# A change to a kernel

A Trainium2 kernel in Tile for eight cores. Each change is traced through the code before it is run; then its result is given, and at the end why.

## The inputs

From the reference program:

~~~python
D_MODEL = 1024
BATCH = 1
SEQ = 256
DEPTH = 2
N_A_LAYERS = DEPTH // 2
N_B_LAYERS = DEPTH - N_A_LAYERS
HEAD_DIM = 64
N_HEADS = D_MODEL // HEAD_DIM
DECAY_LORA = 64
AAA_LORA = 64
GATE_LORA = 160
N_SHIFT_MIX = 6
GN_EPS = 64e-5
RMS_EPS = 1e-6
SB_BLOCK = 128
N_GROUPS = 4
EXPERTS_PER_GROUP = 4
N_EXPERTS = N_GROUPS * EXPERTS_PER_GROUP
TOP_K_INNER = 2
D_EXPERT = 256
kernel_name = "yoco_rwkv7_stickbreak_hmoe"
_drawn_inputs = setup_float32
def setup_float32(seed: int = 0) -> dict:
    key = jax.random.key(0)
    ks = iter(jax.random.split(key, 48))
    C, H, N = D_MODEL, N_HEADS, HEAD_DIM
    nA, nB = N_A_LAYERS, N_B_LAYERS
    G, E, NE, F = N_GROUPS, EXPERTS_PER_GROUP, N_EXPERTS, D_EXPERT
    def nrm(shape, scale):
        return jax.random.normal(next(ks), shape, jnp.float32) * scale
    def unif(shape, lo, hi):
        return jax.random.uniform(next(ks), shape, jnp.float32, lo, hi)
    return {
        "x": nrm((BATCH, SEQ, C), 1.0),
        "norm_mix": 1.0 + nrm((DEPTH, C), 0.02),
        "norm_ffn": 1.0 + nrm((DEPTH, C), 0.02),
        "norm_kv": 1.0 + nrm((C,), 0.02),
        "norm_final": 1.0 + nrm((C,), 0.02),
        "rw_mix": unif((nA, N_SHIFT_MIX, C), 0.0, 1.0),
        "rw_w_rkv": nrm((nA, 3, C, C), C ** -0.5),
        "rw_w0": unif((nA, C), -5.0, -1.0),
        "rw_w1": nrm((nA, C, DECAY_LORA), C ** -0.5),
        "rw_w2": nrm((nA, DECAY_LORA, C), 0.1 * DECAY_LORA ** -0.5),
        "rw_a0": nrm((nA, C), 0.1),
        "rw_a1": nrm((nA, C, AAA_LORA), C ** -0.5),
        "rw_a2": nrm((nA, AAA_LORA, C), 0.1 * AAA_LORA ** -0.5),
        "rw_g1": nrm((nA, C, GATE_LORA), C ** -0.5),
        "rw_g2": nrm((nA, GATE_LORA, C), GATE_LORA ** -0.5),
        "rw_k_k": 0.85 + nrm((nA, C), 0.05),
        "rw_k_a": 1.0 + nrm((nA, C), 0.05),
        "rw_r_k": nrm((nA, H, N), 0.1),
        "rw_lnx_w": 1.0 + nrm((nA, C), 0.02),
        "rw_lnx_b": nrm((nA, C), 0.02),
        "rw_w_out": nrm((nA, C, C), C ** -0.5),
        "w_kv": nrm((C, 2 * C), C ** -0.5),
        "sb_w_q": nrm((nB, C, C), C ** -0.5),
        "sb_w_out": nrm((nB, C, C), C ** -0.5),
        "moe_w_group": nrm((DEPTH, C, G), C ** -0.5),
        "moe_b_group": nrm((DEPTH, G), 0.01),
        "moe_w_inner": nrm((DEPTH, C, G, E), C ** -0.5),
        "moe_b_inner": nrm((DEPTH, G, E), 0.01),
        "moe_w_gate": nrm((DEPTH, NE, C, F), C ** -0.5),
        "moe_w_up": nrm((DEPTH, NE, C, F), C ** -0.5),
        "moe_w_down": nrm((DEPTH, NE, F, C), F ** -0.5),
    }
def setup_float32(seed=0):
    import zlib
    import numpy as np
    out = dict(_drawn_inputs(seed))
    spreads = {}
    factors = {'norm_kv': 3.517,
     'norm_final': 8.281,
     'rw_w1': 6.683,
     'rw_w2': 6.596,
     'rw_lnx_w': 2.965,
     'rw_lnx_b': 2.845,
     'moe_b_group': 3.046,
     'moe_b_inner': 7.629}
    for name, (base, spread) in spreads.items():
        noise = np.random.default_rng([zlib.crc32(name.encode()), seed]).standard_normal(out[name].shape)
        drawn = base * np.exp(spread * noise) if base else spread * noise
        out[name] = __import__('jax').numpy.asarray(drawn.astype(out[name].dtype))
    for name, factor in factors.items():
        out[name] = (out[name] * factor).astype(out[name].dtype)
    return out
def setup_inputs():
    return {k: jnp.asarray(v).astype(jnp.bfloat16) for k, v in setup_float32(0).items()}
~~~

## The kernel

This version passes the check below. Parts that the changes do not touch are left out, as marked.

~~~python
import math
import numpy as np
import ml_dtypes
import concourse.bass as bass
from concourse import mybir
BF = mybir.dt.bfloat16
F32 = mybir.dt.float32
U8 = mybir.dt.uint8
HF = mybir.dt.float16
AF = mybir.ActivationFunctionType
OP = mybir.AluOpType
AX = mybir.AxisListType
ET = mybir.EngineType
G8 = [list(range(8))]
ALL = ("core_a", "core_b", "hbm")
GRP = ("core_a", "core_b")
TAB_E = "exp_and_others"
TAB_L = "natural_log_exp_and_others"
def input_shard_spec():
    return {
        "rw_w_rkv": (None, None, None, ALL),
        "rw_w0": (None, ALL),
# ... lines 23 to 38 left out
def kernel(tc, ins, outs):
# ... lines 40 to 43 left out
    with tc.sbuf_pool(name="sb", bufs=1) as sb, tc.psum_pool(name="ps", bufs=1) as psp, \
            tc.manual_schedule(engines={ET.Activation, ET.PE, ET.DVE, ET.SP}):
        rw = tc.alloc_tile_pool(name="rw", bufs=1)
        cur = [sb]
        def T(shape, name, dt=BF):
            return cur[0].tile(shape, dt, name=name)
        turn = [0]
        def PS(dt=F32, k=None):
            if k is None:
                k = turn[0] % 8
                turn[0] += 1
            return psp.tile([128, 512 if dt == F32 else 1024], dt, name="bank%d" % k, tag="bank%d" % k)
        act.preload_act_table_set(TAB_L)
        P = np.arange(128)[:, None]
# ... lines 58 to 60 left out
        LV = (1, 2, 4, 8, 16, 32, 64)
# ... lines 62 to 81 left out
        xt = rw.tile([128, 2, 1024], BF, name="xt")
# ... lines 83 to 92 left out
        w1 = rw.tile([128, 8, 64], BF, name="w1")
        a1 = rw.tile([128, 8, 64], BF, name="a1")
        g1 = rw.tile([128, 8, 160], BF, name="g1")
        wrkv = rw.tile([128, 3, 8, 128], BF, name="wrkv")
        def load_rkv(n):
            sp.dma_start(out=wrkv[:, n], in_=ins["rw_w_rkv"][0, n].rearrange("(p j) n -> p j n", j=8))
# ... lines 99 to 111 left out
        cut = T([128, 5 * 128], "cut", U8)
# ... lines 113 to 123 left out
        gffn = T([128, 2, 8], "gffn")
        sp.dma_start(out=gffn[:], in_=ins["norm_ffn"].rearrange("l (p j) -> p l j", j=8))
        wo = [T([128, 1024], "wo0"), T([128, 1024], "wo1")]
# ... lines 127 to 142 left out
        def load_moe(l, es=range(4), down=True):
            for e in es:
                sp.dma_start(out=wgate[:, l, e], in_=ins["moe_w_gate"][l, e].rearrange("(p j) f -> p j f", j=8))
                sp.dma_start(out=wup[:, l, e], in_=ins["moe_w_up"][l, e].rearrange("(p j) f -> p j f", j=8))
            if down:
                sp.dma_start(out=wdn[:, l], in_=ins["moe_w_down"][l].rearrange("e f c -> f e c"))
# ... lines 149 to 157 left out
        def C(n):
            o, w = where[n]
            return cbt[:, o:o + w]
        ident, bdh, bd64, ones1k = C("ident"), C("bdh"), C("bd64"), C("ones1k")
        ntri, mbias = C("ntri"), C("mbias")
        identh, cmat = ch[:, 0:128], ch[:, 128:256]
        m3 = cut[:, 256:640].rearrange("p (a s) -> p a s", a=3)
        mab = cut[:, 0:256].rearrange("p (a s) -> p a s", a=2)
        eps_rms, eps_gn = cf[:, 0:1], cf[:, 1:2]
# ... lines 167 to 172 left out
        identf = T([128, 128], "identf", F32)
        pool.tensor_copy(identf[:], identh)
        def v2(ap):
            return ap.rearrange("p (t s) -> p t s", t=2)
# ... lines 177 to 192 left out
        for m in LV:
# ... lines 194 to 198 left out
            else:
                pool.memset(Zs[m][:], 0.0)
        def dummy(bank, n, k=512):
            for _ in range(n):
                pe.matmul(bank[:, 0:k], lhsT=warm[:, 0:128], rhs=warm[:, 0:k], start=True, stop=True)
# ... lines 204 to 227 left out
        def tbank(j):
            b, o = place[j]
            return bt[b][:, o * 256:(o + 1) * 256]
# ... lines 231 to 247 left out
        def bmix(n, w):
            return mixv[:, n, :].unsqueeze(2).to_broadcast([128, 8, w])
# ... lines 250 to 254 left out
        for a, b in ((0, 2), (2, 4), (4, 6), (6, 8)):
            dve.tensor_tensor(xx[:, a:b, 1:256], hn[:, a:b, 0:255], hn[:, a:b, 1:256], OP.subtract)
        def mix_r(js):
            for j in js:
                act.activation(wrq[:, 0, j, :], wrkv[:, 0, j, :], AF.Copy, scale=mixf[:, 0, j:j + 1])
        mix_r(range(5))
        def mul_g(js):
            for j in js:
                act.activation(xg[:, j, :], xx[:, j, :], AF.Copy, scale=mixf[:, 5, j:j + 1])
# ... lines 264 to 270 left out
        def mm_hn(out, w):
            return [lambda j=j: pe.matmul(out, lhsT=w[:, j], rhs=hn[:, j, :], start=(j == 0), stop=False, skip_group_check=True) for j in range(8)]
        def mm_xx(out, w):
            return [lambda j=j: pe.matmul(out, lhsT=w[:, j], rhs=xx[:, j, :], start=False, stop=(j == 7), skip_group_check=True) for j in range(8)]
        def run(l, n=None):
            for _ in range(len(l) if n is None else min(n, len(l))):
                l.pop(0)()
        def flat(ap):
            return ap.rearrange("p j m c -> p j (m c)")
        pk, pwa, pr = PS(k=4), PS(k=5), PS(k=6)
        for j in range(5, 8):
            dve.tensor_scalar(wrq[:, 0, j, :], wrkv[:, 0, j, :], mixf[:, 0, j:j + 1], None, OP.mult)
        def make_xg(js):
            for j in js:
                dve.scalar_tensor_tensor(xg[:, j, :], xx[:, j, :], mixf[:, 5, j:j + 1], hn[:, j, :], OP.mult, OP.add)
# ... lines 286 to 327 left out
        tha = T([128, 256], "tha", F32)
        act.activation(tha[:], pzb[:, 0:256], AF.Tanh, bias=cvf[:, 8:9], scale=0.5)
        run(mm_xx(pr[:, 0:256], wrq[:, 0]))
        mv_ = mm_hn(pv[:, 0:256], wrkv[:, 2]) + mm_xx(pv[:, 0:256], wrq[:, 2])
        run(mv_, 1)
        bb = T([128, 256], "bb", F32)
        def half(t):
            return slice(t * 128, (t + 1) * 128)
        def norm_k(t):
            dve.tensor_tensor(kh[:, half(t)], kh[:, half(t)], prn[:, half(t)], OP.mult)
        def make_bb(t):
            dve.scalar_tensor_tensor(bb[:, half(t)], tha[:, half(t)], 1.0, kh[:, half(t)], OP.add, OP.mult)
        for t in range(2):
# ... lines 341 to 343 left out
            dve.tensor_tensor(cbias[:, t, :], cz[:, t, 64:65].to_broadcast([128, 2]), cf[:, 2:4], OP.mult)
            act.activation(E1[:, t, 0:129], cz[:, t, 0:129], AF.Exp, scale=-C0, bias=cbias[:, t, 0:1])
            act.activation(E2[:, t, 0:129], cz[:, t, 0:129], AF.Exp, scale=C0, bias=cbias[:, t, 1:2])
        norm_k(1)
        make_bb(0)
# ... lines 349 to 352 left out
        KT = T([128, 2, 128], "KT")
        AR = T([128, 2, 2, 128], "AR")
        BT = T([128, 2, 128], "BT")
# ... lines 356 to 374 left out
        def chunk_mats(t, h):
            hs = slice(64 * h, 64 * h + 64)
            b = pMr[t][h] = PS(k=(0, 4, 3, 6)[2 * t + h])
            pe.matmul(b[:, 0:128], lhsT=BT[hs, t, :], rhs=AR[hs, t, 1, :], start=True, stop=True)
            pe.matmul(b[:, 128:384], lhsT=KT[hs, t, :], rhs=AR[hs, t].rearrange("p a s -> p (a s)"), start=True, stop=True)
        def chunk_evac(t, h, half):
            p = pMr[t][h][:, 0:384].rearrange("p (a s) -> p a s", a=3)
            if half == 0:
                dve.copy_predicated(MMr[:, t, h, 1], m3[:, 1], p[:, 1])
            else:
                dve.copy_predicated(MMr[:, t, h, 0::2], m3[:, 0::2], p[:, 0::2])
        pW, pWt = [PS(k=5), PS(k=2)], [PS(k=1), PS(k=7)]
        def W_(t, h):
            return pW[t][:, h * 128:(h + 1) * 128]
        def Wt_(t, h):
            return pWt[t][:, h * 128:(h + 1) * 128]
        def ev(ap, m):
            return ap.rearrange("p h (q u c) -> p h q u c", u=2, c=m)[:, :, :, 0, :]
        def ev1(ap, m):
            return ap.rearrange("p (q u c) -> p q u c", u=2, c=m)[:, :, 0, :]
        for t in range(2):
            for h in range(2):
                pe.matmul(W_(t, h), lhsT=MMab[:, t, h, :], rhs=ident, start=(h == 0), stop=False, skip_group_check=True)
            for h in range(2):
                pe.matmul(Wt_(t, h), lhsT=ident, rhs=MMab[:, t, h, :], start=(h == 0), stop=False, skip_group_check=True)
            if t == 0:
                run(mv_, 2)
        wr = sb.tile([128, 2, 8, 20], BF, name="wr")
        pool.tensor_copy(wr[:, :, :, 0:4], wg_[:].rearrange("p l (j g) -> p l j g", g=4))
        pool.tensor_copy(wr[:, :, :, 4:20], wi_[:].rearrange("p l (j g) -> p l j g", g=16))
        Vc = T([128, 2, 128], "Vc", HF)
        ABK = T([128, 3, 128], "ABK")
        AMV = T([128, 2, 2, 128], "AMV")
# ... lines 408 to 413 left out
        h0 = sb.tile([128, 8, 32], F32, name="h0")
        WT = T([128, 2, 2, 128], "WT")
        def sig(i, step):
            np_ = (128, 32)[i]
            o = eg[0:np_, i, :]
            if step == 0:
                act.activation(o, pg[i][0:np_, 0:256], AF.Exp, scale=-1.0)
            elif step == 1:
                act.activation(o, o, AF.Ln, bias=1.0)
            else:
                act.activation((sg1, sg2)[i][:], o, AF.Exp, scale=-1.0)
        def gap(li, t):
# ... lines 426 to 454 left out
            if (li, t) == (4, 0):
                chunk_evac(0, 1, 0)
                pg[0] = PS(k=0)
                lg.extend(mm_g(pg[0][:, 0:256], 0, 128))
                run(lg, 2)
            if (li, t) == (4, 1):
# ... lines 461 to 463 left out
            if (li, t) == (5, 0):
                ptr[0] = PS(BF, k=4)
                pe.transpose(ptr[0][:, 0:128], AR[:, 1, 0, :], ident)
                pe.transpose(ptr[0][:, 128:256], BT[:, 0, :], ident)
                pe.transpose(ptr[0][:, 256:384], KT[:, 0, :], ident)
                run(lg, 2)
            if (li, t) == (5, 1):
# ... lines 471 to 475 left out
            if (li, t) == (6, 1):
# ... lines 477 to 480 left out
                pg[1] = PS(k=2)
                lg.extend(mm_g(pg[1][0:32, 0:256], 128, 160))
                run(lg, 4)
                pmv[0] = PS(k=0)
# ... lines 485 to 494 left out
        def pmv_mm(t):
            for h in range(2):
                q = 2 * t + h
                pe.matmul(pmv[0][:, q * 64:(q + 1) * 64], lhsT=MMr[:, t, h, 1, :], rhs=Vc[:, t, h * 64:h * 64 + 64], start=True, stop=True)
        def mm_g(out, a, b):
            return [lambda j=j: pe.matmul(out, lhsT=g1[:, j, a:b], rhs=xg[:, j, :], start=(j == 0), stop=(j == 7), skip_group_check=True) for j in range(8)]
        for li, m in enumerate(LV):
            nb = 64 // m
            Z = Zs[m]
            wt = MMab if m == 1 else WT
            for t in range(2):
                wv_ = ev(pW[t][:, 0:256].rearrange("p (h s) -> p h s", h=2), m)
                dve.tensor_tensor(ev(Z[:, t], m), wv_, C("lvm%d" % m).rearrange("p (q c) -> p q c", c=m).unsqueeze(1).to_broadcast([128, 2, nb, m]), OP.mult)
                for h in range(2):
                    pe.matmul(Wt_(t, h), lhsT=Z[:, t, h, :], rhs=wt[:, t, h, :], start=False, stop=False, skip_group_check=True)
                if m == 64:
                    for h in range(2):
                        pe.matmul(Wt_(t, h), lhsT=ident, rhs=ident, start=False, stop=True, skip_group_check=True)
                else:
                    for h in range(2):
                        pe.matmul(ev1(W_(t, h), m), lhsT=wt[:, t, h, :], rhs=ev(Z[:, t], m)[:, h], start=False, stop=False, skip_group_check=True)
                act.copy(WT[:, t], pWt[t][:, 0:256].rearrange("p (h s) -> p h s", h=2))
                gap(li, t)
        px, px1, pst = PS(k=5), PS(k=7), PS(k=4)
        XU = T([128, 2, 2, 128], "XU")
# ... lines 520 to 528 left out
        for h in range(2):
            hs = slice(64 * h, 64 * h + 64)
            pe.matmul(pst[hs, 0:64], lhsT=ABK[:, 2, hs], rhs=Vc[:, 0, hs], start=True, stop=False)
        for h in range(2):
            hs = slice(64 * h, 64 * h + 64)
            pe.matmul(pst[hs, 0:64], lhsT=ABK[:, 1, hs], rhs=XU[:, 0, h, 64:128], start=False, stop=True)
        for h in range(2):
            hs = slice(64 * h, 64 * h + 64)
# ... lines 537 to 542 left out
        YR = T([128, 128], "YR")
        dve.tensor_tensor(YR[:], pyr[:, 0:128], AR[:, 1, 1, :], OP.add)
        py = [PS(k=6), PS(k=5)]
        for t in range(2):
            for h in range(2):
                hs = slice(64 * h, 64 * h + 64)
                o = py[t][hs, 0:128]
                pe.matmul(o, lhsT=Vc[:, t, hs], rhs=MMr[:, t, h, 2, :], start=True, stop=False, skip_group_check=True)
                pe.matmul(o, lhsT=XU[:, t, h, 64:128], rhs=MMr[:, t, h, 0, :], start=False, stop=(t == 0), skip_group_check=True)
        pgs = PS(k=2)
        pe.matmul(pgs[:, 0:256], lhsT=g2a[:], rhs=sg1[:], start=True, stop=False)
        pe.matmul(py[1][:, 0:128], lhsT=S1[:], rhs=YR[:], start=False, stop=True, skip_group_check=True)
        wbk = PS(k=1)
        ysq = T([128, 2, 128], "ysq")
# ... lines 557 to 560 left out
        yg = sb.tile([128, 8, 32], HF, name="yg")
        sig(1, 2)
        act.activation(ysq[:, 0], py[0][:, 0:128], AF.Square)
        act.activation(ysq[:, 1], py[1][:, 0:128], AF.Square)
        pe.matmul(pgs[:, 0:256], lhsT=g2b[:], rhs=sg2[:], start=False, stop=True)
        for t in range(2):
            pe.matmul(pvr[t][:, 0:128], lhsT=bd64, rhs=ysq[:, t], start=True, stop=True)
        for t in range(2):
            act.activation(rg[:, t], pvr[t][:, 0:128], AF.Ln, bias=eps_gn)
        for t in range(2):
            act.activation(rg[:, t], rg[:, t], AF.Exp, scale=-0.5)
# ... lines 572 to 578 left out
        for t in range(2):
            dve.tensor_tensor(yg[:, 4 * t:4 * t + 4], y1[:, t].rearrange("p (s f) -> p s f", s=4),
                              qg[:, t * 128:(t + 1) * 128].rearrange("p (s f) -> p s f", s=4), OP.add)
        pxo = PS(BF, k=3)
        for j in range(8):
            pe.transpose(pxo[:, j * 32:(j + 1) * 32], xo[:].rearrange("p (q j) -> p j q", j=8)[:, j, :], ident[0:32, 0:32])
        act.copy(h0[:], pxo[:, 0:256].rearrange("p (j t) -> p j t", j=8))
        dummy(wbk, 4)
        rw.release()
        cur[0] = mp = tc.alloc_tile_pool(name="mp", bufs=1, reuse_waits="tile")
        id32 = ident[0:32, 0:32]
        class Phase:
            def __init__(self, *outs_, stream=None):
                self.cm = tc.collective(replica_groups=G8, shared_outs=[o[:] for o in outs_], sems=len(outs_))
                self.cc = self.cm.__enter__()
                self.sems = iter(self.cc.sems)
            def send(self, o, i, **kw):
                s = next(self.sems)
                self.cc.wait_inc(s, self.cc.remote_dma_broadcast_einops(o, i, remote_sem=s, **kw), acquire=[o])
            def gather(self, o, i):
                self.send(o, i, repeat="R p f -> S p R f")
            def scatter(self, o, i):
                self.send(o, i, rearrange="R p S f -> S p R f")
            def close(self):
                self.cm.__exit__(None, None, None)
        def pieces(dt):
            return (0, 4), (4, 8)
        def reduce_rows(ph, rc, partial, h, name, dt, fill, after):
            cut = pieces(dt)
            pout = [T([128, 8, hi - lo, 32], "pout%d%s" % (lo, name), dt) for lo, hi in cut]
            pd = {}
            def evac(j):
                i = int(j >= cut[1][0])
                src = pd[j][:, 0:256].rearrange("p (s t) -> p s t", s=8)
                if j % 2 == 0:
                    dve.tensor_copy(pout[i][:, :, j - cut[i][0], :], src)
                else:
                    act.copy(pout[i][:, :, j - cut[i][0], :], src)
                if j == cut[i][1] - 1:
                    ph.scatter(rc[i][:], pout[i][:].rearrange("p s j t -> p s (j t)"))
            partial(pd, evac)
            pr_ = [PS(), PS()]
            for i, (lo, hi) in enumerate(cut):
                pe.matmul(pr_[i][:, 0:32 * (hi - lo)], lhsT=identf[:], rhs=h[:, lo:hi, :].rearrange("p j t -> p (j t)"),
                          start=True, stop=False, skip_group_check=True)
            wb = PS()
            rows, rest = [], []
            for i, (lo, hi) in enumerate(cut):
                dummy(wb, fill[i])
                w = 32 * (hi - lo)
                for r in range(8):
                    pe.matmul(pr_[i][:, 0:w], lhsT=ident if dt == BF else identh, rhs=rc[i][:, r, :], start=False, stop=(r == 7), skip_group_check=True)
                rows.append(pr_[i][:, 0:w].rearrange("p (j t) -> p j t", t=32))
                rest.append(after(i, lo, hi, rows[i]))
                if dt == BF:
                    rest.pop(0)()
            for f in rest:
                f()
            dummy(wb, fill[2])
            return rows
        def stream(ph, bufs, partial, h, gains, name, dt, fill, l=None):
            rc, za, rB = bufs[0:2], bufs[2:4], bufs[4]
            cut = pieces(dt)
            hg = T([128, 8, 32], "hg" + name, HF)
            sq = T([128, 8, 32], "sq" + name)
            pB, pl = PS(), PS()
            hm = T([128, 8, 32], "hm" + name, F32)
            def after(i, lo, hi, rows):
                js = slice(lo, hi)
                if gains is not None:
                    dve.tensor_tensor(hg[:, js], rows, gains[:, js].unsqueeze(2).to_broadcast([128, hi - lo, 32]), OP.mult)
                else:
                    dve.tensor_copy(hg[:, js], rows)
                ph.gather(za[i][:].rearrange("p r j t -> p r (j t)"), hg[:, js].rearrange("p j t -> p (j t)"))
                act.activation(sq[:, js], rows, AF.Square)
                def pe_part():
                    if l is not None:
                        for j in range(lo, hi):
                            pe.matmul(pl[0:32, 0:20], lhsT=hg[:, j, :], rhs=wr[:, l, j, :], start=(j == 0), stop=(j == 7), skip_group_check=True)
                        for j in range(lo, hi):
                            pe.matmul(pl[0:32, 32:33], lhsT=sq[:, j, :], rhs=ones1k[:, 0:1], start=False, stop=(j == 7), skip_group_check=True)
                    for j in range(lo, hi):
                        pe.matmul(pB[:, 0:32], lhsT=ones1k, rhs=sq[:, j, :], start=(j == 0), stop=(j == 7), skip_group_check=True)
                return pe_part
            rows = reduce_rows(ph, rc, partial, h, name, dt, fill, after)
            rs4 = T([32, 1], "rs4" + name, F32)
            rstd = T([128, 32], "rstd" + name, F32)
            rsi = T([32, 1], "rsi" + name, F32)
            if l is not None:
                act.activation(rsi[:], pl[0:32, 32:33], AF.Ln, bias=eps_rms[0:32, :])
                act.activation(rs4[:], rsi[:], AF.Exp, scale=-0.5)
            act.activation(rstd[:], pB[:, 0:32], AF.Ln, bias=eps_rms)
            act.activation(rstd[:], rstd[:], AF.Exp, scale=-0.5)
            ph.gather(rB[:], rstd[:])
            if l == 0:
                with tc.issue_after(ph.cc.last_trigger.ins):
                    fold(wqs, wq, gmix[:, 1, :])
                    fold(wks, wk, gkv[:])
            if l is None:
                for i in range(2):
                    act.copy(hm[:, cut[i][0]:cut[i][1]], rows[i])
                return hm
            act.activation(rsi[:], rsi[:], AF.Exp, scale=0.5)
            lg = T([32, 20], "lg" + name, F32)
            dve.scalar_tensor_tensor(lg[:], pl[0:32, 0:20], rs4[:], brow[:, l, :], OP.mult, OP.add)
            gmax = T([32, 1], "gmax" + name, F32)
            dve.tensor_reduce(gmax[:], lg[:, 0:4], axis=AX.X, op=OP.max)
            off_ = T([32, 4], "off" + name, F32)
            dve.tensor_scalar(off_[:], lg[:, 0:4], gmax[:], -1e30, OP.is_lt, OP.mult)
# ... lines 688 to 693 left out
            sg = T([32, 1], "sg" + name, F32)
            act.activation(eg_[:], d[:], AF.Exp, accum_out=sg[:])
            m8 = T([32, 8], "m8" + name, F32)
            dve.max(m8[:], ilf)
            d2 = T([32, 16], "d2" + name, F32)
            dve.tensor_scalar(d2[:], ilf, m8[:, 0:1], None, OP.subtract)
            e2 = T([32, 16], "e2" + name, F32)
            act.activation(e2[:], d2[:], AF.Exp)
            dve.tensor_tensor(sg[:], sg[:], rsi[:], OP.mult)
            for i in range(2):
                act.copy(hm[:, cut[i][0]:cut[i][1]], rows[i])
            em = T([32, 16], "em" + name, F32)
            s2 = T([32, 1], "s2" + name, F32)
            dve.scalar_tensor_tensor(em[:], ilf, m8[:, 1:2], e2[:], OP.is_ge, OP.mult, accum_out=s2[:])
            den = T([32, 1], "den" + name, F32)
            dve.tensor_tensor(den[:], sg[:], s2[:], OP.mult)
            dve.reciprocal(den[:], den[:])
            diag = T([32, 16, 32], "diag" + name)
            dve.scalar_tensor_tensor(diag[:], em[:].unsqueeze(2).to_broadcast([32, 16, 32]), den[:],
                                     id32.unsqueeze(1).to_broadcast([32, 16, 32]), OP.mult, OP.mult)
            return hm, diag
        def out_proj(src, w):
            def partial(pd, evac):
                for j in range(8):
                    pd[j] = PS()
                    pe.matmul(pd[j][:, 0:256], lhsT=w[:].rearrange("p (q j) -> p j q", j=8)[:, j, :],
                              rhs=src[:].rearrange("p s t -> p (s t)"), start=True, stop=True)
                    evac(j)
            return partial
        def buffers(name, dt, gate):
            r = [T([128, 8, 32 * (hi - lo)], "rc%d%s" % (lo, name), dt) for lo, hi in pieces(dt)]
            r += [T([128, 8, hi - lo, 32], "za%d%s" % (lo, name), HF) for lo, hi in pieces(dt)]
            r += [T([128, 8, 32], "rB" + name, F32)]
            return r + ([T([128, 8, 128], "gx" + name)] if gate else [])
        def acc(za, dt):
            (_, n), _ = pieces(dt)
            return lambda j: za[int(j >= n)][:, :, j - n * int(j >= n), :]
        def toks(ap):
            return ap.rearrange("p (r t) -> p r t", r=8)
        def moe(l, ph, bufs, diag, name):
            za, rB, gx = acc(bufs[2:4], HF), bufs[4], bufs[5]
            gp, up = [], []
            def gateup(e, js, which=(0, 1)):
                for i in which:
                    w = (wgate, wup)[i]
                    for j in js:
                        pe.matmul((gp, up)[i][e][:, 0:256], lhsT=w[:, l, e, j, :], rhs=za(j), start=(j == 0), stop=(j == 7))
            def new():
                gp.append(PS())
                up.append(PS())
            hh = T([128, 4, 256], "hh" + name)
            def buf(n, dt=BF):
                return mp.tile([128, 256], dt, name=n, tag=n, bufs=4)
            gs, th, s1, ug = [None] * 4, [None] * 4, [None] * 4, [None] * 4
            def scaled(e):
                gs[e], th[e] = buf("gs", F32), buf("th", F32)
                dve.tensor_tensor(toks(gs[e][:]), toks(gp[e][:, 0:256]), rB[:], OP.mult)
            def sigm(e, i):
                if i == 0:
                    act.activation(th[e][:], gs[e][:], AF.Exp, scale=-1.0)
                elif i == 1:
                    act.activation(th[e][:], th[e][:], AF.Ln, bias=1.0)
                else:
                    act.activation(th[e][:], th[e][:], AF.Exp, scale=-1.0)
            def silu(e, eng=dve):
                s1[e] = buf("s1")
                eng.tensor_tensor(s1[e][:], th[e][:], gs[e][:], OP.mult)
            def gated(e, eng=dve):
                ug[e] = buf("ug")
                dve.tensor_tensor(toks(ug[e][:]), toks(up[e][:, 0:256]), gx[:, :, 32 * e:32 * e + 32], OP.mult)
                return eng.tensor_tensor(hh[:, e, :], s1[e][:], ug[e][:], OP.mult)
            new()
            gateup(0, range(4))
            gateup(0, range(4, 8))
            scaled(0)
            sigm(0, 0)
            new()
            gateup(1, range(8), (0,))
            gateup(1, range(4), (1,))
            pgb = PS()
            pe.matmul(pgb[:], lhsT=onesb[0:32, :], rhs=diag[:].rearrange("t g k -> t (g k)"), start=True, stop=True)
            gateup(1, range(4, 8), (1,))
            scaled(1)
            gb = T([128, 4, 2, 128], "gb" + name)
            act.copy(gb[:, :, 0, :], pgb[:].rearrange("p (g f) -> p g f", g=4))
            dve.tensor_copy(gb[:, :, 1, :], gb[:, :, 0, :])
            ph.scatter(gx[:], gb[:].rearrange("p g u f -> p (g u) f"))
            ph.close()
            sigm(0, 1)
            sigm(1, 0)
# ... lines 784 to 788 left out
            new()
            gateup(2, range(8), (0,))
            scaled(2)
            for i in range(3):
                sigm(2, i)
            new()
            gateup(3, range(8), (0,))
            gateup(2, range(8), (1,))
            gateup(3, range(8), (1,))
            if l == 0:
                dve.tensor_copy(wgate[0:1, 1, 1, 0, 0:1], gx[0:1, 0, 0:1])
                load_moe(1, (1, 2), False)
            gated(0, pool)
            scaled(3)
# ... lines 803 to 809 left out
            gated(2)
            silu(3)
            gated(3)
            def partial(pd, evac):
                def down(j, es):
                    for e in es:
                        pe.matmul(pd[j][:, 0:256], lhsT=wdn[:, l, e, :].rearrange("p (q j) -> p j q", j=8)[:, j, :],
                                  rhs=hh[:, e, :], start=(e == 0), stop=(e == 3), skip_group_check=True)
                for j in range(4):
                    pd[j] = PS()
                    down(j, (0, 1, 2))
                for j in range(4):
                    down(j, (3,))
                    evac(j)
                for j in range(4, 8):
                    pd[j] = PS()
                    down(j, (0, 1, 2, 3))
                    evac(j)
            return partial
        wqs = T([128, 8, 128], "wqs", HF)
        wks = T([128, 8, 128], "wks", HF)
        wvs = T([128, 8, 128], "wvs", HF)
        def fold(o_, w_, g_):
            return pool.tensor_tensor(o_[:], w_[:], g_.unsqueeze(2).to_broadcast([128, 8, 128]), OP.mult)
        bf = buffers("a0", HF, True)
        ph = Phase(*bf)
        h1, diag = stream(ph, bf, out_proj(yg, wo[0]), h0, gffn[:, 0, :], "a0", HF, (4, 1, 0), 0)
        part = moe(0, ph, bf, diag, "m0")
        bf = buffers("m0", BF, False)
        ph = Phase(*bf)
        h2 = stream(ph, bf, part, h1, None, "m0", BF, (0, 0, 0))
        ph.close()
        za2, rB2 = acc(bf[2:4], BF), bf[4]
        dve.tensor_copy(wgate[0:1, 1, 3, 0, 0:1], rB2[0:1, 0, 0:1])
        load_moe(1, (3,))
        qk = T([128, 2, 256], "qk", HF)
        bq, bk, pvt = PS(), PS(), PS()
        for js in (range(4), range(4, 8)):
            for b, w in ((bk, wks), (bq, wqs)):
                for j in js:
                    pe.matmul(b[:, 0:256], lhsT=w[:, j, :], rhs=za2(j), start=(j == 0), stop=(j == 7))
        dve.tensor_tensor(toks(qk[:, 1, :]), toks(bk[:, 0:256]), rB2[:], OP.mult)
        dve.scalar_tensor_tensor(toks(qk[:, 0, :]), toks(bq[:, 0:256]), 0.125, rB2[:], OP.mult, OP.mult)
        b1, b2 = [PS(), PS()], [PS(), PS()]
        for b in b1 + b2:
            pe.matmul(b[:, 0:128], lhsT=ident, rhs=mbias, start=True, stop=False, skip_group_check=True)
            pe.matmul(b[:, 256:384], lhsT=ident, rhs=mbias, start=False, stop=False, skip_group_check=True)
        def scores(b, h, last):
            hs = slice(64 * h, 64 * h + 64)
            pe.matmul(b[:, 0:256], lhsT=qk[hs, 1, 0:128], rhs=qk[hs, 0, :], start=False, stop=last, skip_group_check=True)
            pe.matmul(b[:, 256:384], lhsT=qk[hs, 1, 128:256], rhs=qk[hs, 0, 128:256], start=False, stop=last, skip_group_check=True)
        for h in range(2):
            scores(b1[h], h, True)
        for j in range(8):
            pe.matmul(pvt[:, 0:256], lhsT=wvs[:, j, :], rhs=za2(j), start=(j == 0), stop=(j == 7))
        for h in range(2):
            scores(b2[h], h, False)
        ab = T([128, 2, 384], "ab", F32)
        ex = T([128, 2, 384], "ex", F32)
# ... lines 869 to 875 left out
        for h in range(2):
            act.activation(ln[:, h], ex[:, h], AF.Ln, bias=1.0)
        vt2 = T([128, 256], "vt2", HF)
        dve.tensor_tensor(toks(vt2[:]), toks(pvt[:, 0:256]), rB2[:], OP.mult)
        pvv = PS(HF)
        V = T([128, 2, 128], "V", HF)
        po_ = PS()
        for t in range(2):
            pe.transpose(pvv[:, t * 128:(t + 1) * 128], vt2[:, t * 128:(t + 1) * 128], identh)
        dve.tensor_tensor(u[:, 0], b1[0][:, 0:384], ln[:, 0], OP.max)
        dve.tensor_tensor(u[:, 1], b1[1][:, 0:384], ln[:, 1], OP.max)
        dve.tensor_copy(V[:], v2(pvv[:, 0:256]))
        wb2 = PS()
        dummy(wb2, 4, 256)
        for h in range(2):
            pe.matmul(b2[h][:, 0:256], lhsT=ntri, rhs=u[:, h, 0:256], start=False, stop=False, skip_group_check=True)
            pe.matmul(b2[h][:, 256:384], lhsT=ntri, rhs=u[:, h, 256:384], start=False, stop=False, skip_group_check=True)
            pe.matmul(b2[h][:, 128:256], lhsT=nones[:], rhs=u[:, h, 256:384], start=False, stop=True, skip_group_check=True)
            act.activation(at[:, h], b2[h][:, 0:384], AF.Exp)
        dummy(wb2, 2, 256)
        for h in range(2):
            hs = slice(64 * h, 64 * h + 64)
            pe.matmul(po_[hs, 0:256], lhsT=V[:, 0, hs], rhs=at[:, h, 0:256], start=True, stop=False, skip_group_check=True)
            pe.matmul(po_[hs, 128:256], lhsT=V[:, 1, hs], rhs=at[:, h, 256:384], start=False, stop=True, skip_group_check=True)
        oa = T([128, 8, 32], "oa", HF)
        act.copy(oa[:], po_[:, 0:256].rearrange("p (s f) -> p s f", s=8))
        dummy(wb2, 1, 256)
        bf = buffers("a1", HF, True)
        ph = Phase(*bf)
        h3, diag = stream(ph, bf, out_proj(oa, wo[1]), h2, gffn[:, 1, :], "a1", HF, (4, 1, 0), 1)
        part = moe(1, ph, bf, diag, "m1")
        hg4 = T([128, 8, 32], "hg4", HF)
        sq4 = T([128, 8, 32], "sq4")
        pt4 = [PS(HF), PS(HF)]
        pm4 = PS()
        rcs = [T([128, 8, 32 * (hi - lo)], "rcf%d" % lo) for lo, hi in pieces(BF)]
        fa = [T([32, 8, 256], "fa%d" % i) for i in range(4)]
        ph = Phase(*rcs, *fa)
        def after(i, lo, hi, rows):
            js = slice(lo, hi)
            act.activation(sq4[:, js], rows, AF.Square)
            dve.tensor_tensor(hg4[:, js], rows, gfin[:, js].unsqueeze(2).to_broadcast([128, hi - lo, 32]), OP.mult)
            def pe_part():
                for j in range(lo, hi):
                    pe.matmul(pm4[0:32, 0:1], lhsT=sq4[:, j, :], rhs=ones1k[:, 0:1], start=(j == 0), stop=(j == 7))
                for j in range(lo, hi):
                    pe.transpose(pt4[j // 4][0:32, (j % 4) * 128:(j % 4 + 1) * 128], hg4[:, j, :], identh)
            return pe_part
        reduce_rows(ph, rcs, part, h3, "m1", BF, (0, 0, 0), after)
        rs4 = T([32, 1], "rs4", F32)
        act.activation(rs4[:], pm4[0:32, 0:1], AF.Ln, bias=eps_rms[0:32, :])
        act.activation(rs4[:], rs4[:], AF.Exp, scale=-0.5)
        fo = T([32, 128, 8], "fo")
        for i in range(4):
            qs = slice(32 * i, 32 * i + 32)
            dve.tensor_scalar(fo[:, qs, 0:4].rearrange("t q j -> t j q"), pt4[0][0:32, 0:512].rearrange("t (j q) -> t j q", j=4)[:, :, qs], rs4[:], None, OP.mult)
            act.activation(fo[:, qs, 4:8].rearrange("t q j -> t j q"), pt4[1][0:32, 0:512].rearrange("t (j q) -> t j q", j=4)[:, :, qs], AF.Copy, scale=rs4[:])
            ph.gather(fa[i][:], fo[:, qs, :].rearrange("t q j -> t (q j)"))
        ph.close()
        for i in range(4):
            sp.dma_start(out=outs[0][0].rearrange("(r p) c -> p r c", p=32)[:, :, 256 * i:256 * i + 256], in_=fa[i][:])
        mp.release()
~~~

## The check

Each version is built for the chip and then run in the instruction-level simulator with its race detector on. The run must end, and the outputs must be finite and agree with the reference within bounds. A version can fail by a data race, a semaphore race, a deadlock, NaN or inf, wrong values, a read of memory that it has not written, or a refusal by the build. The simulator fills memory that was never written with NaN and refuses most reads of bytes that still belong to an earlier tile. Tile gives a tile its slot at its first write; tiles of one tag take their slots in the order in which the code first writes them, while other ready work may be reordered; a deadlock over slots is found when the kernel is built.

## Change 1, to the kernel above

~~~diff
--- before.py
+++ after.py
@@ -602,13 +602,13 @@
             def close(self):
                 self.cm.__exit__(None, None, None)
         def pieces(dt):
-            return (0, 4), (4, 8)
-        def reduce_rows(ph, rc, partial, h, name, dt, fill, after):
+            return [(0, 4), (4, 6), (6, 8)] if dt == BF else [(0, 2), (2, 4), (4, 6), (6, 8)]
+        def reduce_rows(ph, rc, partial, h, name, dt, fill, after, banks, spare):
             cut = pieces(dt)
             pout = [T([128, 8, hi - lo, 32], "pout%d%s" % (lo, name), dt) for lo, hi in cut]
             pd = {}
             def evac(j):
-                i = int(j >= cut[1][0])
+                i = [j < hi for lo, hi in cut].index(True)
                 src = pd[j][:, 0:256].rearrange("p (s t) -> p s t", s=8)
                 if j % 2 == 0:
                     dve.tensor_copy(pout[i][:, :, j - cut[i][0], :], src)
@@ -617,32 +617,33 @@
                 if j == cut[i][1] - 1:
                     ph.scatter(rc[i][:], pout[i][:].rearrange("p s j t -> p s (j t)"))
             partial(pd, evac)
-            pr_ = [PS(), PS()]
+            own = [PS(k=b) for b in banks]
+            pr_ = []
             for i, (lo, hi) in enumerate(cut):
-                pe.matmul(pr_[i][:, 0:32 * (hi - lo)], lhsT=identf[:], rhs=h[:, lo:hi, :].rearrange("p j t -> p (j t)"),
-                          start=True, stop=False, skip_group_check=True)
-            wb = PS()
+                w = 32 * (hi - lo)
+                pr_.append(own[i % 3][:, 128 * (i // 3):128 * (i // 3) + w])
+                pe.matmul(pr_[i], lhsT=identf[:], rhs=h[:, lo:hi, :].rearrange("p j t -> p (j t)"),
+                          start=(i < 3), stop=False, skip_group_check=True)
             rows, rest = [], []
             for i, (lo, hi) in enumerate(cut):
-                dummy(wb, fill[i])
-                w = 32 * (hi - lo)
+                if fill[i]:
+                    dummy(PS(k=spare), fill[i])
                 for r in range(8):
-                    pe.matmul(pr_[i][:, 0:w], lhsT=ident if dt == BF else identh, rhs=rc[i][:, r, :], start=False, stop=(r == 7), skip_group_check=True)
-                rows.append(pr_[i][:, 0:w].rearrange("p (j t) -> p j t", t=32))
+                    pe.matmul(pr_[i], lhsT=ident if dt == BF else identh, rhs=rc[i][:, r, :], start=False, stop=(r == 7), skip_group_check=True)
+                rows.append(pr_[i].rearrange("p (j t) -> p j t", t=32))
                 rest.append(after(i, lo, hi, rows[i]))
-                if dt == BF:
+                if i > 0:
                     rest.pop(0)()
-            for f in rest:
-                f()
-            dummy(wb, fill[2])
+            rest.pop(0)()
             return rows
-        def stream(ph, bufs, partial, h, gains, name, dt, fill, l=None):
-            rc, za, rB = bufs[0:2], bufs[2:4], bufs[4]
+        def stream(ph, bufs, partial, h, gains, name, dt, fill, banks, spare, kB, l=None):
             cut = pieces(dt)
+            n = len(cut)
+            rc, za, rB = bufs[0:n], bufs[n:2 * n], bufs[2 * n]
             hg = T([128, 8, 32], "hg" + name, HF)
             sq = T([128, 8, 32], "sq" + name)
-            pB, pl = PS(), PS()
             hm = T([128, 8, 32], "hm" + name, F32)
+            pBl = []
             def after(i, lo, hi, rows):
                 js = slice(lo, hi)
                 if gains is not None:
@@ -652,22 +653,26 @@
                 ph.gather(za[i][:].rearrange("p r j t -> p r (j t)"), hg[:, js].rearrange("p j t -> p (j t)"))
                 act.activation(sq[:, js], rows, AF.Square)
                 def pe_part():
+                    if lo == 0:
+                        pBl.append(PS(k=kB))
+                    b = pBl[0]
+                    for j in range(lo, hi):
+                        pe.matmul(b[:, 64:96], lhsT=ones1k, rhs=sq[:, j, :], start=(j == 0), stop=(j == 7), skip_group_check=True)
                     if l is not None:
                         for j in range(lo, hi):
-                            pe.matmul(pl[0:32, 0:20], lhsT=hg[:, j, :], rhs=wr[:, l, j, :], start=(j == 0), stop=(j == 7), skip_group_check=True)
+                            pe.matmul(b[0:32, 32:33], lhsT=sq[:, j, :], rhs=ones1k[:, 0:1], start=False, stop=(j == 7), skip_group_check=True)
                         for j in range(lo, hi):
-                            pe.matmul(pl[0:32, 32:33], lhsT=sq[:, j, :], rhs=ones1k[:, 0:1], start=False, stop=(j == 7), skip_group_check=True)
-                    for j in range(lo, hi):
-                        pe.matmul(pB[:, 0:32], lhsT=ones1k, rhs=sq[:, j, :], start=(j == 0), stop=(j == 7), skip_group_check=True)
+                            pe.matmul(b[0:32, 0:20], lhsT=hg[:, j, :], rhs=wr[:, l, j, :], start=False, stop=(j == 7), skip_group_check=True)
                 return pe_part
-            rows = reduce_rows(ph, rc, partial, h, name, dt, fill, after)
+            rows = reduce_rows(ph, rc, partial, h, name, dt, fill, after, banks, spare)
+            pl, pB = pBl[0], pBl[0][:, 64:96]
             rs4 = T([32, 1], "rs4" + name, F32)
             rstd = T([128, 32], "rstd" + name, F32)
             rsi = T([32, 1], "rsi" + name, F32)
             if l is not None:
                 act.activation(rsi[:], pl[0:32, 32:33], AF.Ln, bias=eps_rms[0:32, :])
                 act.activation(rs4[:], rsi[:], AF.Exp, scale=-0.5)
-            act.activation(rstd[:], pB[:, 0:32], AF.Ln, bias=eps_rms)
+            act.activation(rstd[:], pB, AF.Ln, bias=eps_rms)
             act.activation(rstd[:], rstd[:], AF.Exp, scale=-0.5)
             ph.gather(rB[:], rstd[:])
             if l == 0:
@@ -675,7 +680,7 @@
                     fold(wqs, wq, gmix[:, 1, :])
                     fold(wks, wk, gkv[:])
             if l is None:
-                for i in range(2):
+                for i in range(n):
                     act.copy(hm[:, cut[i][0]:cut[i][1]], rows[i])
                 return hm
             act.activation(rsi[:], rsi[:], AF.Exp, scale=0.5)
@@ -700,7 +705,7 @@
             e2 = T([32, 16], "e2" + name, F32)
             act.activation(e2[:], d2[:], AF.Exp)
             dve.tensor_tensor(sg[:], sg[:], rsi[:], OP.mult)
-            for i in range(2):
+            for i in range(n):
                 act.copy(hm[:, cut[i][0]:cut[i][1]], rows[i])
             em = T([32, 16], "em" + name, F32)
             s2 = T([32, 1], "s2" + name, F32)
@@ -715,7 +720,7 @@
         def out_proj(src, w):
             def partial(pd, evac):
                 for j in range(8):
-                    pd[j] = PS()
+                    pd[j] = PS(k=j)
                     pe.matmul(pd[j][:, 0:256], lhsT=w[:].rearrange("p (q j) -> p j q", j=8)[:, j, :],
                               rhs=src[:].rearrange("p s t -> p (s t)"), start=True, stop=True)
                     evac(j)
@@ -726,12 +731,15 @@
             r += [T([128, 8, 32], "rB" + name, F32)]
             return r + ([T([128, 8, 128], "gx" + name)] if gate else [])
         def acc(za, dt):
-            (_, n), _ = pieces(dt)
-            return lambda j: za[int(j >= n)][:, :, j - n * int(j >= n), :]
+            cut = pieces(dt)
+            def chunk(j):
+                i = [j < hi for lo, hi in cut].index(True)
+                return za[i][:, :, j - cut[i][0], :]
+            return chunk
         def toks(ap):
             return ap.rearrange("p (r t) -> p r t", r=8)
         def moe(l, ph, bufs, diag, name):
-            za, rB, gx = acc(bufs[2:4], HF), bufs[4], bufs[5]
+            za, rB, gx = acc(bufs[4:8], HF), bufs[8], bufs[9]
             gp, up = [], []
             def gateup(e, js, which=(0, 1)):
                 for i in which:
@@ -739,8 +747,9 @@
                     for j in js:
                         pe.matmul((gp, up)[i][e][:, 0:256], lhsT=w[:, l, e, j, :], rhs=za(j), start=(j == 0), stop=(j == 7))
             def new():
-                gp.append(PS())
-                up.append(PS())
+                e = len(gp)
+                gp.append(PS(k=(4, 6, 2, 3)[e]))
+                up.append(PS(k=(5, 7, 0, 4)[e]))
             hh = T([128, 4, 256], "hh" + name)
             def buf(n, dt=BF):
                 return mp.tile([128, 256], dt, name=n, tag=n, bufs=4)
@@ -763,14 +772,14 @@
                 dve.tensor_tensor(toks(ug[e][:]), toks(up[e][:, 0:256]), gx[:, :, 32 * e:32 * e + 32], OP.mult)
                 return eng.tensor_tensor(hh[:, e, :], s1[e][:], ug[e][:], OP.mult)
             new()
-            gateup(0, range(4))
-            gateup(0, range(4, 8))
+            for lo, hi in pieces(HF):
+                gateup(0, range(lo, hi))
             scaled(0)
             sigm(0, 0)
             new()
             gateup(1, range(8), (0,))
             gateup(1, range(4), (1,))
-            pgb = PS()
+            pgb = PS(k=1)
             pe.matmul(pgb[:], lhsT=onesb[0:32, :], rhs=diag[:].rearrange("t g k -> t (g k)"), start=True, stop=True)
             gateup(1, range(4, 8), (1,))
             scaled(1)
@@ -816,13 +825,13 @@
                         pe.matmul(pd[j][:, 0:256], lhsT=wdn[:, l, e, :].rearrange("p (q j) -> p j q", j=8)[:, j, :],
                                   rhs=hh[:, e, :], start=(e == 0), stop=(e == 3), skip_group_check=True)
                 for j in range(4):
-                    pd[j] = PS()
+                    pd[j] = PS(k=(1, 6, 2, 5)[j])
                     down(j, (0, 1, 2))
                 for j in range(4):
                     down(j, (3,))
                     evac(j)
                 for j in range(4, 8):
-                    pd[j] = PS()
+                    pd[j] = PS(k=(7, 3, 0, 4)[j - 4])
                     down(j, (0, 1, 2, 3))
                     evac(j)
             return partial
@@ -833,18 +842,19 @@
             return pool.tensor_tensor(o_[:], w_[:], g_.unsqueeze(2).to_broadcast([128, 8, 128]), OP.mult)
         bf = buffers("a0", HF, True)
         ph = Phase(*bf)
-        h1, diag = stream(ph, bf, out_proj(yg, wo[0]), h0, gffn[:, 0, :], "a0", HF, (4, 1, 0), 0)
+        h1, diag = stream(ph, bf, out_proj(yg, wo[0]), h0, gffn[:, 0, :], "a0", HF, (4, 0, 0, 0), (0, 1, 2), 4, 3, 0)
         part = moe(0, ph, bf, diag, "m0")
         bf = buffers("m0", BF, False)
         ph = Phase(*bf)
-        h2 = stream(ph, bf, part, h1, None, "m0", BF, (0, 0, 0))
+        h2 = stream(ph, bf, part, h1, None, "m0", BF, (0, 0, 0), (1, 6, 2), 4, 5)
         ph.close()
-        za2, rB2 = acc(bf[2:4], BF), bf[4]
+        za2, rB2 = acc(bf[3:6], BF), bf[6]
+        turn[0] = 3
         dve.tensor_copy(wgate[0:1, 1, 3, 0, 0:1], rB2[0:1, 0, 0:1])
         load_moe(1, (3,))
         qk = T([128, 2, 256], "qk", HF)
         bq, bk, pvt = PS(), PS(), PS()
-        for js in (range(4), range(4, 8)):
+        for js in [range(lo, hi) for lo, hi in pieces(BF)]:
             for b, w in ((bk, wks), (bq, wqs)):
                 for j in js:
                     pe.matmul(b[:, 0:256], lhsT=w[:, j, :], rhs=za2(j), start=(j == 0), stop=(j == 7))
@@ -902,12 +912,11 @@
         dummy(wb2, 1, 256)
         bf = buffers("a1", HF, True)
         ph = Phase(*bf)
-        h3, diag = stream(ph, bf, out_proj(oa, wo[1]), h2, gffn[:, 1, :], "a1", HF, (4, 1, 0), 1)
+        h3, diag = stream(ph, bf, out_proj(oa, wo[1]), h2, gffn[:, 1, :], "a1", HF, (4, 0, 0, 0), (0, 1, 2), 4, 3, 1)
         part = moe(1, ph, bf, diag, "m1")
         hg4 = T([128, 8, 32], "hg4", HF)
         sq4 = T([128, 8, 32], "sq4")
-        pt4 = [PS(HF), PS(HF)]
-        pm4 = PS()
+        pt4, pm4_ = [], []
         rcs = [T([128, 8, 32 * (hi - lo)], "rcf%d" % lo) for lo, hi in pieces(BF)]
         fa = [T([32, 8, 256], "fa%d" % i) for i in range(4)]
         ph = Phase(*rcs, *fa)
@@ -916,12 +925,17 @@
             act.activation(sq4[:, js], rows, AF.Square)
             dve.tensor_tensor(hg4[:, js], rows, gfin[:, js].unsqueeze(2).to_broadcast([128, hi - lo, 32]), OP.mult)
             def pe_part():
+                if lo == 0:
+                    pm4_.append(PS(k=5))
+                    pt4.extend([PS(HF, k=7), PS(HF, k=3)])
+                pm4 = pm4_[0]
                 for j in range(lo, hi):
                     pe.matmul(pm4[0:32, 0:1], lhsT=sq4[:, j, :], rhs=ones1k[:, 0:1], start=(j == 0), stop=(j == 7))
                 for j in range(lo, hi):
                     pe.transpose(pt4[j // 4][0:32, (j % 4) * 128:(j % 4 + 1) * 128], hg4[:, j, :], identh)
             return pe_part
-        reduce_rows(ph, rcs, part, h3, "m1", BF, (0, 0, 0), after)
+        reduce_rows(ph, rcs, part, h3, "m1", BF, (0, 0, 0), after, (1, 6, 2), 4)
+        pm4 = pm4_[0]
         rs4 = T([32, 1], "rs4", F32)
         act.activation(rs4[:], pm4[0:32, 0:1], AF.Ln, bias=eps_rms[0:32, :])
         act.activation(rs4[:], rs4[:], AF.Exp, scale=-0.5)
~~~

### Trace

1. Hunks in order.
 - `pieces`: three pieces for BF, (0,4),(4,6),(6,8), and four pairs for HF.
 - `reduce_rows`: takes `banks` and `spare`. The accumulators are slices of three banks, piece 3 shares `own[0]` at columns 128:192, dummies go to the spare bank, and `rest` is popped one trip late.
 - `stream`: buffers are cut by `n`. `pl` and `pB` merge into one bank `kB` (0:20, 32:33, 64:96). The `hm` copies loop over n.
 - `out_proj`: bank j. `acc`: general index. `moe`: `bufs[4:8]`, `[8]`, `[9]`; fixed banks for gp, up, pgb and the eight down tiles.
 - Top level: fill of four for HF, `bf[3:6]`, `bf[6]`, `turn[0] = 3`, three-piece `js`.
 - Final phase: `pm4` and `pt4` are created in the first `pe_part`, on banks 5, 7 and 3.

2. Buffer lists and semaphores. For HF with a gate, `buffers` returns 4 rc, 4 za, rB and gx, so ten entries: rc at 0:4, za at 4:8, rB at 8, gx at 9. `stream` uses `bufs[0:n]`, `bufs[n:2 * n]`, `bufs[2 * n]` with n=4, which agrees with `moe`. For BF without a gate there are 3+3+1=7, and the top level takes `bf[3:6]` and `bf[6]`. `Phase` opens `sems=len(outs_)`. The sends are 4 scatters, 4 gathers, rB and gx, ten for ten semaphores. The m0 phase has 3+3+1=7 for 7, and the last phase has 3 scatters and 4 gathers for 3 `rcs` and 4 `fa`. Each send takes its own `next(self.sems)`, so the iterator neither runs dry nor shares a semaphore.

3. Does `evac` send a whole piece? With HF, j=0 gives `[True,...].index(True)`=0 and column 0; j=1 gives column 1 and `j == cut[0][1] - 1`, so it scatters. For j=5, i=2, column 1, scatter; j=7, i=3, column 1, scatter. With BF, j=3 sends piece 0, j=5 piece 1 and j=7 piece 2. A pout piece of [128,8,2,32] folds to [128,8,64], the shape of rc. The gather sources are [128,64] against za seen as [128,8,64]. Every element of each source is written before its send. `acc` indexes identically: HF j=5 reads `za[2]` column 1.

4. Does piece 3 share bank `own[0]` safely? The PE seeds i=0 into 0:64 with `start=(i < 3)` true, then i=1 and 2 into other banks, then i=3 into 128:192 with start false. The Trainium skill's PSUM page says a first_mm matmul clears the bits of the whole 2 KiB bank over the quadrants written, and that a later matmul on clear bits overwrites. Both outputs cover 128 partitions. Matmuls complete in program order by the TensorE page, so the seed of piece 3 overwrites stale data and its eight rc matmuls add. No later start touches that bank while rows are live: dummies use bank 4 and the statistics bank 3. For BF there are three pieces and three banks, with widths 128, 64, 64.

5. Same bank, two engines: PE writes piece 3 while DVE and ACT read `rows[0]`. All are accesses of one tile, and Tile orders same-bank accesses of two engines within a tensor. The PE's piece 3 therefore waits for `hg` and `sq` of piece 0, which wait only for piece 0's earlier matmuls and for nothing of piece 3. No cycle and no collision.

6. Pops of `rest`. HF: i=0 appends f0; i=1 appends f1 and runs f0; i=2 runs f1; i=3 runs f2; the closing `rest.pop(0)()` runs f3. BF: f0, f1, then f2. Each runs once and in order, so `lo == 0` creates the tile before any use. `pBl[0]` and `pm4_[0]` are read after `reduce_rows` returned.

7. The merged statistics bank. In f0 the first instruction is `b[:, 64:96]` with j=0, start true, all 128 partitions: the whole bank is cleared. Next j=1 adds. Then `b[0:32, 32:33]` j=0, start false, overwrites on clear bits and j=1 adds; `b[0:32, 0:20]` likewise. In f3, j=6 and 7 add everywhere. Could 64:96 have set bits in 0:20? Bits are set per quadrant and column addressed, so no. All three carry `skip_group_check=True`. The readers take `pl[0:32, 32:33]`, `pB` and `pl[0:32, 0:20]`, all written. With l None only 64:96 is written and only it is read.

8. Bank lifetimes through `moe`. After stream a0: banks 0,1,2 hold rows, 3 statistics, 4 dummies, and 5,6,7 evacuated `pd`. gp0/up0 on 4/5 and gp1/up1 on 6/7 follow finished readers. `pgb` on 1 follows `act.copy(hm...)` of `rows[1]`. gp2 on 2 and up2 on 0 follow the other copies, including `rows[3]` in bank 0. gp3 on 3 follows the `lg` read. up3 on 4 follows gp0, read by `scaled(0)`. In the code, all these readers stand before the new writers and need none of their results. Lines 784 to 788 and 803 to 809 are left out and not guessed at.

9. Down tiles: banks 1 (pgb, copied to gb), 6 (gp1), 2 (gp2), 5 (up0, read in `gated(0, pool)` by DVE). j=4..7: 7 (up1), 3 (gp3), 0 (up2), 4 (up3). The down products need hh of the same experts, so the `up` reads precede them anyway. Then rows on 1,6,2 and statistics on 5 take banks of `pd[0..3]`, each evacuated in `partial`.

10. `turn[0] = 3`: on the printed calls bq, bk, pvt take 3,4,5; b1 6,7; b2 0,1; pvv 2; po_ 3; wb2 4. Bank 5 held m0's statistics, read by `rstd`; 1, 6, 2 held rows, read into hm. po_ over bq and wb2 over bk come after both were scaled into `qk`. `out_proj` a1 on 0..7 then meets b2 after its Exp, pvv after `V`, po_ after `oa`, wb2 after its last dummy. For a0, bank 3 held `pxo`, copied to `h0`; bank 1 `wbk`, whose dummies come earlier.

11. Final phase: `pm4` on 5 and `pt4` on 7 and 3 follow evacuated `pd[3]`, `pd[4]`, `pd[5]`. Transposes clear bits in banks 7 and 3 only, so the sum in bank 5 survives. Piece (0,4) fills `pt4[0]`; (4,6) and (6,8) fill `pt4[1]`; all 512 columns of each are written before `fo`. fp16 rows of 128 are even and aligned, as two-byte transposes demand.

12. Python and legality: `n` is set before use; `fill` has four entries for HF and three for BF; rearranges act on slices. No engine gains a forbidden operand. Split buffers keep their total size.

13. Weighing: no fault followed from any step. The riskiest access is piece 3's start-free seed in the bank of piece 0; `start=(i < 3)` with piece 0 issued first closes it. Residual doubt lies in the left-out lines and in the larger semaphore count per collective, on which the Trainium skill sets no per-collective limit. The forecast is a pass.

Verdict before the run: it passes the check (chance of passing: 87 in 100).

### Result

The version passed the check.

## Why change 1 passed

A near version read memory that it had not written, or went out of bounds:

~~~text
concourse.bass_interp.WorkerFailure: Worker process crashed during simulation: 1 (exit code 1), 2 (exit code 1), 4 (exit code 1), 5 (exit code 1), 6 (exit code 1), 7 (exit code 1), 8 (exit code 1)
Worker 1 raised RuntimeError: Attempt to read data for psum tensor bank3_816 (id: 51) accessed memory that's potentially conflicting with
- bank3_759 (line 55, id: 42)
~~~

From that version to this one:

~~~diff
--- before.py
+++ after.py
@@ -657,11 +657,11 @@
                         pBl.append(PS(k=kB))
                     b = pBl[0]
+                    for j in range(lo, hi):
+                        pe.matmul(b[:, 64:96], lhsT=ones1k, rhs=sq[:, j, :], start=(j == 0), stop=(j == 7), skip_group_check=True)
                     if l is not None:
                         for j in range(lo, hi):
-                            pe.matmul(b[0:32, 0:20], lhsT=hg[:, j, :], rhs=wr[:, l, j, :], start=(j == 0), stop=(j == 7), skip_group_check=True)
+                            pe.matmul(b[0:32, 32:33], lhsT=sq[:, j, :], rhs=ones1k[:, 0:1], start=False, stop=(j == 7), skip_group_check=True)
                         for j in range(lo, hi):
-                            pe.matmul(b[0:32, 32:33], lhsT=sq[:, j, :], rhs=ones1k[:, 0:1], start=False, stop=(j == 7), skip_group_check=True)
-                    for j in range(lo, hi):
-                        pe.matmul(b[:, 64:96], lhsT=ones1k, rhs=sq[:, j, :], start=(j == 0 and l is None), stop=(j == 7), skip_group_check=True)
+                            pe.matmul(b[0:32, 0:20], lhsT=hg[:, j, :], rhs=wr[:, l, j, :], start=False, stop=(j == 7), skip_group_check=True)
                 return pe_part
             rows = reduce_rows(ph, rc, partial, h, name, dt, fill, after, banks, spare)
~~~

The new statistics bank is the fragile place. One tile on bank `kB` holds three sums: columns 0:20 and 32:33 on partitions 0 to 31, and 64:96 on all 128. Only one start is used for the three. The passing order issues it on `b[:, 64:96]`, an output over 128 partitions, with `start=(j == 0)`. The skill page on PSUM states the deciding rule: a first_mm matmul clears the written-bits of the bank only in the 32-partition quadrants it writes. A full-height start therefore clears all four quadrants, and the two later sums with `start=False` overwrite on clear bits.

The near version's start for `l` 0 and 1 sat on `b[0:32, 0:20]`, which clears quadrant 0 only. Its `b[:, 64:96]` used `start=(j == 0 and l is None)`, false there, so in partitions 32 to 127 the first product met bits an earlier tile had left set and would add to its bytes. The message says just that: a read of `bank3_816` touches `bank3_759`. Bank 3 is `kB` in the two streams that have a router. The older tile is likely `pd[3]` of `out_proj`; the message does not name it. With `l` None, the near version's start was already full-height.

On a chip. No chip run of this version is shown, and a pass in the simulator leaves that open.

The trace in hindsight. Step 7 decided it: it runs the first trip on `b[:, 64:96]`, notes the start over all 128 partitions and finds the whole bank cleared before the two sums on 0:32. Step 7 holds. One clause of step 5 is false: `hg` and `sq` of piece 0 do wait for something of piece 3, its seed, which the PE writes earlier into the same bank of the same tile; that seed needs only `identf` and `h`, so the conclusion that no cycle arises stands. Step 13 names piece 3's seed in `own[0]` as the riskiest access, while the near version broke in the statistics bank that step 7 had closed. The result settles its doubt about the semaphore count per collective: ten in one phase were accepted. Step 9 leans on the read of `up1`, whose call is not printed, and step 10 on the left-out lines, such as 869 to 875, taking no further bank; the run does not contradict them.

To carry over. When several sums are merged into one PSUM bank under a single start, check that the starting matmul's output covers every 32-partition quadrant that the later start-free matmuls write, not only the right bank.
